# A change to a kernel

A Trainium2 kernel in raw Bass. Each change is traced through the code before it is run; then its result is given, and at the end why.

## The inputs

From the reference program:

~~~python
D_MODEL = 1024
BATCH = 1
SEQ = 256
DEPTH = 2
N_A_LAYERS = DEPTH // 2
N_B_LAYERS = DEPTH - N_A_LAYERS
D_RNN = D_MODEL
LRU_BLOCKS = 4
LRU_BLOCK_W = D_RNN // LRU_BLOCKS
CONV_W = 4
LRU_C = 8.0
N_HEADS = 8
HEAD_DIM = D_MODEL // N_HEADS
ROT_DIM = HEAD_DIM // 4
ROPE_THETA = 500000.0
MOBA_BLOCK = 256
MOBA_TOPK = 3
Q_CHUNK = 64
N_EXPERTS = 64
N_GROUPS = 8
TOPK_GROUPS = 4
TOPK_EXPERTS = 8
D_EXPERT = 256
D_SHARED = 256
ROUTED_SCALE = 2.5
MOE_ROW_BLOCK = 256
PLE_DIM = 256
DN_ALPHA = (2 * DEPTH) ** 0.25
DN_BETA = (8 * DEPTH) ** -0.25
LN_EPS = 1e-5
kernel_name = 'yoco_rglru_moba_moe_deepnorm'
~~~

The reference program's inputs, by name, type and shape:

~~~text
x: float32 [1, 256, 1024]
p: float32 [2, 1, 256, 256]
ln_g: float32 [2, 2, 1024]
ln_b: float32 [2, 2, 1024]
a_w_in: float32 [1, 1024, 2048]
a_b_in: float32 [1, 2048]
a_conv_w: float32 [1, 4, 1024]
a_conv_b: float32 [1, 1024]
a_gate_a_w: float32 [1, 4, 256, 256]
a_gate_a_b: float32 [1, 4, 256]
a_gate_i_w: float32 [1, 4, 256, 256]
a_gate_i_b: float32 [1, 4, 256]
a_lambda: float32 [1, 1024]
a_w_out: float32 [1, 1024, 1024]
kv_ln_g: float32 [1024]
kv_ln_b: float32 [1024]
w_kv: float32 [1024, 2048]
b_w_q: float32 [1, 1024, 1024]
b_w_o: float32 [1, 1024, 1024]
router_w: float32 [2, 1024, 64]
router_b: float32 [2, 64]
exp_w_gate: float32 [2, 64, 1024, 256]
exp_w_up: float32 [2, 64, 1024, 256]
exp_w_down: float32 [2, 64, 256, 1024]
sh_w_gate: float32 [2, 1024, 256]
sh_w_up: float32 [2, 1024, 256]
sh_w_down: float32 [2, 256, 1024]
ple_w: float32 [2, 256, 1024]
ple_gate_w: float32 [2, 1024, 1024]
~~~

## The kernel

This version passes the check below. Parts that the changes do not touch are left out, as marked.

~~~python
from contextlib import ExitStack
import numpy as np
import concourse.bass as bass
from concourse import mybir
F32 = mybir.dt.float32
F32R = mybir.dt.float32r
BF16 = mybir.dt.bfloat16
I32 = mybir.dt.int32
ALU = mybir.AluOpType
ACT = mybir.ActivationFunctionType
AX_X = mybir.AxisListType.X
P = 128
D = 1024
KC = D // P
T = 256
TC = T // P
HALF = 512
# ... lines 18 to 20 left out
NE, NG, EPG = 64, 8, 8
TOPG, TOPE = 4, 8
DE = 256
FC = DE // P
ROUTED_SCALE = 2.5
PLE = 256
LAYERS = 2
ALPHA = float((2 * LAYERS) ** 0.25)
LN_EPS = 1e-5
KV_NORM = 2
LRU_C = 8.0
SCALE = float(DH) ** -0.5
CAP = 64
NJ = T // CAP
OVER = 32
NCOL = NJ * NE + 1
# ... lines 37 to 62 stand in the diff
TABLE = 4 + OVER + 8
NITER_MIN = 1
NITER_MAX = 1 + OVER // 4
AWAY = 1000.0
UNIT = 2048
# ... lines 68 to 70 left out
GU = KC * 2 * DE
C_ID, C_IOTA, C_ROPE = 0, P, P + CAP
# ... lines 73 to 83 left out
def build(nc, xt_d, x_d, pt_d, cst_d, cstb_d, chan_d, rows_d, tab_d, win_d, gates_d, wout_d, shared_d,
          router_d, experts_d, ple_d, pgate_d, wkv_d, wq_d, wo_d, out_d):
    ctx = ExitStack()
    with ctx:
# ... lines 88 to 98 left out
        x_res = sb("x_res", [P, TC, D])
# ... lines 100 to 102 left out
        xT = sb("xT", [P, KC, T])
        ptk = sb("ple_in", [P, 2, T])
        cst = sb("cst", [P, C_N])
        chan = sb("chan", [P, V_N])
        rb = sb("router_bias", [P, LAYERS, NE])
# ... lines 108 to 115 left out
        tab = sb("tab", [1, LAYERS, 4, TABLE], I32)
        order = sb("order", [1, LAYERS, NE], I32)
# ... lines 118 to 134 left out
        oh = cut_split("onehot", [P, TC, 2 * P])
        ohw = cut(TC * P).rearrange("p (c s) -> p c s", c=TC)
# ... lines 137 to 175 left out
        PS = ctx.enter_context(nc.psum_tensor("ps", [P, 8, HALF], F32))
        ident = cst[:, C_ID:C_ID + P]
# ... lines 178 to 186 left out
        out_s = sem("out_stored")
        names = {}
        def S(name):
            if name not in names:
                names[name] = sem(name)
            return names[name]
# ... lines 193 to 197 left out
        def E(s):
            if s == 5:
                return flat
            u = 15 if s == 6 else 3 * s
            return W[:, u:u + 3, :].rearrange("p a n -> p (a n)")
# ... lines 203 to 210 left out
        def planned_after(L):
            planned(f"ple_{L}", 3)
            for i in range(4):
                planned(f"pg{i}_{L}", 4 + i)
            planned(f"ln2_{L}", 11)
        def planned_shared(L):
            for i in range(3):
                planned(f"sh{i}_{L}", 3 * SHARED_SLOT + i)
# ... lines 219 to 231 left out
        def kmajor(name):
            return unit(name).rearrange("p (k n) -> p k n", k=2)
        def arrived(eng, name):
            u, n = loaded_at[name]
            eng.wait_ge(unit_sem[u], n)
        def mix_bank(L, c, h):
            return (2 * c + h) ^ (2 * L)
        def half(h):
            return slice(h * HALF, h * HALF + HALF)
        def own(c):
            return slice(c * P, c * P + P)
        def link(eng, s, counter, ins):
            counter[0] += 1
            ins.then_inc(s, 1)
# ... lines 246 to 248 left out
        def _(sp):
            def load(name, src):
                sp.dma_start(unit(name), src).then_inc(unit_sem[loaded_at[name][0]], 16)
            def gate_up(L, p, src):
                sp.dma_start(E(SLOT_OF[p])[:, 0:GU], src[:, 0:GU]).then_inc(S(f"gu{p // 2 % 4}_loaded_{L}"), 16)
            def down(L, p, src):
                sp.dma_start(E(SLOT_OF[p])[:, GU:EXPERT], src[:, GU:EXPERT]).then_inc(S(f"down{p // 2 % 4}_loaded_{L}"), 16)
            def expert(L, p):
                gate_up(L, p, experts_d[L, p])
                down(L, p, experts_d[L, p])
            def chosen(L, e):
                return experts_d[L, bass.ds(e, 1)].rearrange("a p n -> (a p) n")
            for j in range(2):
                sp.dma_start(xT[:, 4 * j:4 * j + 4, :], xt_d[:, 4 * j:4 * j + 4, :]).then_inc(S(f"xT{j}_loaded"), 16)
# ... lines 263 to 267 left out
            load("gates1", gates_d[1])
            for i in range(4, 8):
                load(f"win{i}", win_d[i])
            for i in range(4):
                load(f"wout{i}", wout_d[i])
# ... lines 273 to 295 stand in the diff
                n = sp.value_load(tab[0:1, L, 0, TABLE - 1:TABLE], min_val=NITER_MIN, max_val=NITER_MAX)
                with sp.Fori(0, n) as i:
                    for b in range(2):
                        ps = [sp.value_load(tab[0:1, L, 1, bass.ds(i * 4 + 2 * b + s, 1)], min_val=0, max_val=NE - 1)
                              for s in range(2)]
# ... lines 301 to 308 stand in the diff
                            down(L, TAIL + 2 * b + s, chosen(L, es[s]))
                sp.wait_ge(S(f"down_mm_{L}"), 2 * IN_GROUP[TAIL - 1] + 2)
                load(f"ple_{L}", ple_d[L])
                for i in range(4):
                    load(f"pg{i}_{L}", pgate_d[L, i])
# ... lines 314 to 320 stand in the diff
            gate_up(0, 4, experts_d[0, 4])
            n = expert_loop(0)
            for i in range(3):
                load(f"wk{i}", wkv_d[0, i])
            last = sp.value_load(tab[0:1, 0, 0, TABLE - 2:TABLE - 1], min_val=NITER_MIN - 1, max_val=NITER_MAX - 1)
            sp.wait_ge(S("down_mm_0"), last * 4 + (2 * GROUPS + 2))
# ... lines 327 to 332 left out
            sp.wait_ge(S("down_mm_0"), n * 4 + 2 * GROUPS)
            for i in range(1, 4):
                load(f"wv{i}", wkv_d[1, i])
            sp.wait_ge(S("ple_mm"), 1)
            sp.wait_ge(S("pgate_mm"), TC * 2)
            for i in range(4):
# ... lines 339 to 363 stand in the diff
                return nc.tensor.matmul(out, lhsT, rhs, start=first, stop=last, skip_group_check=shared_bank)
            def bank(b, n=HALF):
                return PS[:, b, 0:n]
            for b in range(KC):
                if b < 2:
                    pe.wait_ge(S(f"win0_{b}_loaded"), 16)
                elif b % 2 == 0:
                    arrived(pe, f"win{b // 2}")
# ... lines 372 to 374 left out
                for k in range(KC):
                    if b == 0 and k % 4 == 0:
                        pe.wait_ge(S(f"xT{k // 4}_loaded"), 16)
                    m = mm(bank(4 + b % 4, T), w[:, b % 2, k, :], xT[:, k, :], k == 0, k == KC - 1)
                m.then_inc(S("xb_mm"), 1)
            def gates(b):
                if b == 0:
                    arrived(pe, "gates0")
                    arrived(pe, "gates1")
# ... lines 384 to 387 left out
                for g in range(2):
                    w = unit(f"gates{g}").rearrange("p (n c d) -> p n c d", n=4, c=2)
                    for cc in range(2):
                        m = mm(PS[:, b % 4, g * T:g * T + T], w[:, n, cc, dc * P:dc * P + P],
                               xc[:, 2 * n + cc, :], cc == 0, cc == 1)
                m.then_inc(S("gate_mm"), 1)
            def y_block(b):
                if b % 2 == 0:
                    arrived(pe, f"win{4 + b // 2}")
# ... lines 397 to 401 left out
                for k in range(KC):
                    m = mm(bank(4 + b % 4, T), w[:, b % 2, k, :], xT[:, k, :], k == 0, k == KC - 1)
# ... lines 404 to 409 left out
            def mix(L, c, h):
                lhs, name = (yv, "wout") if L == 0 else (oT, "wo")
                if c == 0 and h == 0:
                    for i in range(4):
                        arrived(pe, f"{name}{i}")
                for k in range(KC):
# ... lines 416 to 419 left out
                    m = mm(bank(mix_bank(L, c, h)), lhs[:, k, own(c)], kmajor(f"{name}{k // 2}")[:, k % 2, half(h)],
                           k == 0, k == KC - 1)
                m.then_inc(S("mix_mm"), 1)
            def turn(src, c, b, done, ready=None, count=0):
                for j in range(2):
                    if ready:
                        pe.wait_ge(S(ready), count + j)
                    for k in range(4):
# ... lines 428 to 433 stand in the diff
                    for k in range(KC):
                        m = mm(PS[:, 4 + 2 * c, 0:NE], xT[:, k, own(c)], routw[:, k, L * NE:L * NE + NE], k == 0, k == KC - 1)
                    m.then_inc(S("logit_mm"), 1)
                def residual(c, h):
                    mm(bank(2 * c + h), cst[:, C_AI:C_AI + P], x_res[:, c, half(h)], True, False, True)
                def sort():
                    pe.wait_ge(S("placed"), L + 1)
                    pe.wait_ge(S("rank_t_out"), L + 1)
                    for j in range(2):
                        mm(PS[:, 7, j * P:j * P + P], mwT[:, j * P:j * P + P], place, True, True)
                    mm(PS[:, 7, 2 * P:2 * P + NE], crep, place[:, 0:NE], True, True)
                    mm(PS[0:1, 7, 2 * P + NE:3 * P], cst[:, C_CM + 3:C_CM + 4], place[:, 0:NE], True, True
                       ).then_inc(S("sorted_mm"), 1)
                def gather(q, bank_no):
                    for kk in range(2):
                        k = 2 * q + kk
                        for j, part in enumerate((x_hi, x_lo)):
                            for c in range(TC):
                                m = mm(PS[:, bank_no, kk * 2 * P:(kk + 1) * 2 * P], part[:, c, k * P:k * P + P],
                                       oh[:, c, :], j == 0 and c == 0, j == 1 and c == TC - 1)
                    m.then_inc(S(f"gather_mm_{L}"), 1)
                def scatter(c, last):
                    for j, part in enumerate((y_hi, y_lo)):
                        for h in range(2):
                            m = mm(bank(2 * c + h), ohT[:, own(c)], part[:, half(h)], False, last and j == 1, True)
                    m.then_inc(S(f"scatter_mm_{L}"), 1)
                mix(L, 0, 0)
                mix(L, 0, 1)
                mix(L, 1, 0)
                turn(x_res, 0, 4, "xT_mm", "x1_out", 4 * L + 1)
# ... lines 464 to 471 stand in the diff
                residual(1, 1)
                pe.wait_ge(S("picked"), TC * (L + 1))
                for c in range(TC):
                    for cc in range(c + 1):
                        mm(PS[:, 4, c * NE:c * NE + NE], upper_b if cc == c else ones_b, selb[:, cc, 0, :],
                           cc == 0, cc == c)
                for cc in range(TC):
                    mm(PS[:, 4, TC * NE:TC * NE + NE], ones_b, selb[:, cc, 0, :], cc == 0, cc == TC - 1)
                for cc in range(TC):
                    m = mm(PS[:, 4, 2 * P:3 * P], selb[:, cc, :, :].rearrange("p a e -> p (a e)"), ones_b,
                           cc == 0, cc == TC - 1)
# ... lines 483 to 492 stand in the diff
                nc.tensor.transpose(PS[:, 4, P:2 * P], w8.rearrange("p c e -> p (c e)"), ident
                                    ).then_inc(S("rank_t_mm"), 1)
                def overflow():
                    pe.wait_ge(S("over"), 1 * L + 1)
                    pe.wait_ge(S(f"turned_{L}"), 4)
# ... lines 498 to 504 stand in the diff
                        pe.wait_ge(S(f"hidT_{L}"), g)
                        pe.wait_ge(S(f"turned_{L}"), g)
                        for q in range(4):
                            if q >= 2:
                                pe.wait_ge(S(f"gathered_{L}"), it * 4 + (q - 1))
                            gather(q, 6 + q % 2)
                    for j, n in loads:
                        pe.wait_ge(S(f"gu{j}_loaded_{L}"), n)
# ... lines 513 to 523 stand in the diff
                                   E(slot)[:, k * 2 * DE:(k + 1) * 2 * DE], k == 0, k == KC - 1, True)
                    m.then_inc(S(f"gu_mm_{L}"), 1)
                    if not first:
                        pe.wait_ge(S(f"y_out_{L}"), g * 2)
                    if next_gather:
                        pe.wait_ge(S(f"onehot_{L}"), it + 2)
                        gather(0, 4)
                        gather(1, 5)
# ... lines 532 to 534 left out
                    if next_gather:
                        for q in (2, 3):
                            pe.wait_ge(S(f"gathered_{L}"), it * 4 + (3 + q))
                            gather(q, 2 + q)
                    pe.wait_ge(S(f"hidden_{L}"), g + 1)
                    for f in range(FC):
                        m = nc.tensor.transpose(PS[:, 6, f * P:f * P + P], hh[:, f * P:f * P + P], ident)
# ... lines 542 to 545 left out
                    for c in range(TC):
                        m = nc.tensor.transpose(PS[:, 7, (2 + c) * P:(3 + c) * P], ohw[:, c, :], ident)
                    m.then_inc(S(f"turn_mm_{L}"), 1)
                    for j, n in loads:
                        pe.wait_ge(S(f"down{j}_loaded_{L}"), n)
                    if shared:
                        arrived(pe, f"sh2_{L}")
                    pe.wait_ge(S(f"hidT_{L}"), g + 1)
                    if next_gather:
                        pe.wait_ge(S(f"gathered_{L}"), it * 4 + 8)
                    for h in range(2):
                        for f in range(FC):
                            for s, slot in enumerate(slots):
                                r = s * rows
                                m = mm(PS[r:r + rows, 4 + h, :], hT[:, f, r:r + rows],
                                       E(slot)[:, GU + f * D + h * HALF:GU + f * D + h * HALF + HALF],
                                       f == 0, f == FC - 1, True)
                        m.then_inc(S(f"down_mm_{L}"), 1)
                for g in range(GROUPS):
                    ps = range(STARTS[g], STARTS[g + 1])
                    expert_group(g, g // 2, g % 2, [SLOT_OF[p] for p in ps] or [SHARED_SLOT],
                                 [(p // 2 % 4, 32 * (p // 8) + 32) for p in ps[::2]], g == 0,
                                 next_gather=g % 2 == 1 and g < GROUPS - 1, shared=SIZES[g] == 0)
                    if g == 3:
                        overflow()
                pe.wait_ge(S("table"), L + 1)
                n = pe.value_load(tab[0:1, L, 0, TABLE - 1:TABLE], min_val=NITER_MIN, max_val=NITER_MAX)
# ... lines 573 to 600 stand in the diff
                pgate(0, 0)
                turn(x_res, 1, 2, "xT_mm", "x2_out", 4 * L + 3)
                pgate(0, 1)
                pe.wait_ge(S("xT_out"), 12 * L + 4 + 4)
                pgate(1, 0)
                if L == 0:
                    turn(x_res, 0, 0, "xT_mm", "x_out", 1)
                    pe.wait_ge(S("norm_z"), 1)
                    turn(z, 0, 4, "hT_mm")
                pgate(1, 1)
            moe(0)
            after(0)
            def project(lhs, name, c, h, b, done, ks=range(KC)):
                for k in ks:
                    m = mm(bank(b), lhs[:, k, own(c)], kmajor(f"{name}{k // 2}")[:, k % 2, half(h)], k == 0, k == KC - 1)
                if KC - 1 in ks:
# ... lines 617 to 620 left out
            for i in range(4):
                arrived(pe, f"wk{i}")
# ... lines 623 to 625 left out
            turn(x_res, 1, 2, "xT_mm", "x_out", 3)
# ... lines 627 to 634 left out
            for i in range(4):
                arrived(pe, f"wq{i}")
            project(xT, "wq", 0, 0, 4, "q_mm")
            heads(1, 2, "k_rope", 4)
            project(xT, "wq", 0, 1, 5, "q_mm")
            project(xT, "wq", 1, 0, 6, "q_mm")
            heads(0, 4, "q_rope", 2)
            project(xT, "wq", 1, 1, 7, "q_mm")
            def values_in(h, c, ks):
                project(hkT, "wv", c, h, 2 * h + c, "v_mm", ks)
            def head_scores(h):
# ... lines 646 to 648 left out
                mm(PS[:, b, 0:P], qT[:, h, 0:P], kT[:, h, 0:P], True, False, True)
                mm(PS[:, b, 0:P], ident_b, causal_b, False, True, True)
                mm(PS[:, b, P:3 * P], qT[:, h, P:T], kT[:, h, :], True, False, True)
                mm(PS[:, b, 2 * P:3 * P], ident_b, causal_b, False, True, True).then_inc(S("score_mm"), 1)
            def head_turn(h):
# ... lines 654 to 657 left out
                for j in range(3):
                    m = nc.tensor.transpose(PS[:, b, j * P:j * P + P], prob[:, h % 2, j * P:j * P + P], ident)
# ... lines 660 to 712 left out
        def _(act):
            def a(out, in_, f, **kw):
                return nc.scalar.activation(out, in_, f, **kw)
            act.dma_start(chan[:, :], chan_d).then_inc(S("chan_loaded"), 16)
            act.dma_start(rb[:, :, :], rows_d[8 * D:8 * D + LAYERS * NE].rearrange("(a l e) -> a l e", a=1, l=LAYERS)
                          .broadcast_to([P, LAYERS, NE])).then_inc(small, 16)
# ... lines 719 to 727 left out
            for b in range(KC):
                act.wait_ge(S("xb_mm"), b + 1)
# ... lines 730 to 733 left out
            for b in range(KC):
                act.wait_ge(S("gate_mm"), b + 1)
                a(th[:, b, :], PS[:, b % 4, 0:T], ACT.Sigmoid, bias=chan[:, V_GA + b:V_GA + b + 1]
                  ).then_inc(S("gate_out"), 1)
                a(ig[:, b, :], PS[:, b % 4, T:2 * T], ACT.Sigmoid, bias=chan[:, V_GI + b:V_GI + b + 1]
# ... lines 739 to 752 left out
            def deviation(q, c):
                act.wait_ge(S("norm_var"), TC * q + c + 1)
                a(lnv[:, c, 0:1], mv[:, c, 1:2], ACT.Sqrt, bias=eps[:, 0:1]).then_inc(S("norm_sd"), 1)
            def copy_xT(n, c, b):
                for j in range(2):
                    act.wait_ge(S("xT_mm"), 4 * n + 2 * c + j + 1)
                    a(xT[:, 4 * j:4 * j + 4, own(c)], PS[:, b + j, :].rearrange("p (k s) -> p k s", k=4), ACT.Copy
                      ).then_inc(S("xT_out"), 1)
            def moe(L):
                def rounded(c):
# ... lines 763 to 765 left out
                    a(x_hi[:, c, :], x_res[:, c, :], ACT.Copy).then_inc(S("x_hi"), 1)
                def scores(c):
                    act.wait_ge(S("logit_mm"), 2 * L + c + 1)
                    a(score[:, c, :], PS[:, 4 + 2 * c, 0:NE], ACT.Sigmoid).then_inc(S("scored"), 1)
# ... lines 770 to 773 left out
                scores(0)
                copy_xT(3 * L, 1, 6)
                rounded(1)
                scores(1)
                a(warm[:, 0:1], eps[:, 0:1], ACT.Silu)
# ... lines 779 to 785 stand in the diff
                a(mwT, PS[:, 4, 0:2 * P], ACT.Copy).then_inc(S("rank_t_out"), 1)
                def expert_group(g, it, b, first=False, own_gather=False, next_gather=False):
                    if own_gather:
                        for q in range(4):
                            act.wait_ge(S(f"gather_mm_{L}"), it * 4 + (1 + q))
                            gathered(q, 6 + q % 2)
                    act.wait_ge(S(f"gu_mm_{L}"), g + 1)
                    if not first:
                        act.wait_ge(S(f"hidden_{L}"), g)
                    a(sg, PS[:, 6, 0:DE], ACT.Silu).then_inc(S(f"silu_{L}"), 1)
                    if next_gather:
                        for q in range(4):
                            act.wait_ge(S(f"gather_mm_{L}"), it * 4 + (5 + q))
                            gathered(q, 4 + q % 2)
                    act.wait_ge(S(f"turned_{L}"), g + 1)
                    for h in range(2):
                        act.wait_ge(S(f"down_mm_{L}"), g * 2 + h + 1)
                        a(y_hi[:, half(h)], PS[:, 4 + h, :], ACT.Copy, scale=wslot[:, 0:1]
                          ).then_inc(S(f"y_hi_{L}"), 1)
                for g in range(GROUPS):
                    expert_group(g, g // 2, g % 2, g == 0, next_gather=g % 2 == 1 and g < GROUPS - 1)
                    if g == 5:
                        act.wait_ge(S("table"), 1 * L + 1)
                        act.dma_start(ptk[:, :, :], pt_d[:, L]).then_inc(S("ple_in"), 16)
                n = act.value_load(tab[0:1, L, 0, TABLE - 1:TABLE], min_val=NITER_MIN, max_val=NITER_MAX)
                with act.Fori(0, n) as i:
# ... lines 812 to 819 stand in the diff
                deviation(3 * L + 1, 1)
                gate(L, 0, 0)
                copy_xT(3 * L + 1, 1, 2)
                gate(L, 0, 1)
            moe(0)
            after(0)
            def kv_gain(c, b):
                for k in range(KC):
                    if k % 4 == 0:
                        act.wait_ge(S("hT_mm"), 2 * c + k // 4 + 1)
                    a(hkT[:, k, own(c)], PS[:, b + k // 4, (k % 4) * P:(k % 4 + 1) * P], ACT.Identity,
                      scale=chan[:, V_KG + k:V_KG + k + 1], bias=chan[:, V_KB + k:V_KB + k + 1]).then_inc(S("hT_out"), 1)
            def tokens_out(n, mm_done, done, c, h, b):
                act.wait_ge(S(mm_done), n)
                a(tokm[:, c, half(h)], PS[:, b, :], ACT.Copy).then_inc(S(done), 1)
            def heads_out(n, dst, c, b, done):
                act.wait_ge(S("heads_mm"), n)
                a(dst[:, 0:4, own(c)], PS[:, b, :].rearrange("p (k s) -> p k s", k=4), ACT.Copy).then_inc(S(done), 1)
            def values_out(n, h, c):
                act.wait_ge(S("v_mm"), n)
                a(vt[:, c, half(h)], PS[:, 2 * h + c, :], ACT.Copy).then_inc(S("v_out"), 1)
# ... lines 841 to 905 left out
        def _(pool):
# ... lines 907 to 913 left out
        def _(dve):
            count = [0]
            def step(ins):
                link(dve, chain, count, ins)
# ... lines 918 to 933 left out
            for b in range(KC):
# ... lines 935 to 938 left out
                for k in range(1, 4):
                    w = chan[:, V_CW + 8 * k + b:V_CW + 8 * k + b + 1]
                    ins = v.scalar_tensor_tensor(xc[:, b, :], x4[:, k:k + T], w, xc[:, b, :], ALU.mult, ALU.add)
                    if k < 3:
                        step(ins)
                    else:
                        ins.then_inc(S("conv"), 1)
# ... lines 946 to 953 left out
            def recur(j):
# ... lines 955 to 959 left out
                for b in range(4 * j, 4 * j + 4):
                    ins = v.tensor_tensor_scan(xc[:, b, :], th[:, b, :], sq[:, b, :], 0.0, ALU.mult, ALU.add)
# ... lines 962 to 969 left out
            def half_stats(c, h, src):
                v.bn_stats(stats[:, c, h, :], src[:, c, half(h)]).then_inc(chain, 1)
                count[0] += 1
            def variance(q, c):
                dve.wait_ge(chain, count[0])
                v.bn_aggr(mv[:, c, :], stats[:, c, :, :].rearrange("p a b -> p (a b)")).then_inc(S("norm_var"), 1)
                dve.wait_ge(S("norm_var"), TC * q + c + 1)
# ... lines 977 to 989 left out
            def residual(c, h, b, z):
                step(v.scalar_tensor_tensor(z[:, c, half(h)], x_res[:, c, half(h)], ALPHA, PS[:, b, :],
                                            ALU.mult, ALU.add))
                half_stats(c, h, z)
            def moe(L):
# ... lines 995 to 1001 left out
                def route(c):
                    dve.wait_ge(S("scored"), 2 * L + c + 1)
                    step(v.tensor_tensor(choice[:, c, :], score[:, c, :], rb[:, L, :], ALU.add))
                    for g in range(NG):
                        ins = v.max(m8[:, c, g, :], choice[:, c, g * EPG:g * EPG + EPG])
# ... lines 1007 to 1044 left out
                for c in range(TC):
                    ins = matches(oh[:, c, :], rank0[:, c, :], 4, CAP)
                ins.then_inc(S(f"onehot_{L}"), 1)
# ... lines 1048 to 1050 left out
                for c in range(TC):
                    ins = v.tensor_scalar(w8[:, c, :], w8[:, c, :], wsum[:, c, 1:2], ROUTED_SCALE, ALU.mult, ALU.mult)
# ... lines 1053 to 1055 left out
                v.scalar_tensor_tensor(krow, PS[:, 4, TC * NE:TC * NE + NE], float(NE), cst[:, C_KEY:C_KEY + NE],
                                       ALU.mult, ALU.add).then_inc(S("counted"), 1)
                dve.wait_ge(chain, count[0])
                step(v.scalar_tensor_tensor(sortv[:, 0:1], crep[:, 0:1], cst[:, C_CM:C_CM + 1], cst[:, C_CM + 1:C_CM + 2],
                                            ALU.mult, ALU.add))
                dve.wait_ge(S("counted"), L + 1)
                step(v.tensor_scalar(below, krow, sortv[:, 0:1], None, ALU.is_lt))
                step(v.tensor_reduce(sortv[:, 1:2], below, AX_X, ALU.add))
# ... lines 1064 to 1066 left out
                for c in range(TC):
                    ins = v.tensor_tensor(rankt[:, c, 0:NOBLK].rearrange("p (j e) -> p j e", j=NJ),
# ... lines 1069 to 1071 left out
                v.tensor_scalar(order[0:1, L, :], PS[0:1, 7, 2 * P + NE:3 * P], 0.0, None, ALU.add).then_inc(S("ordered"), 1)
                step(v.tensor_scalar(ovr[:, 1, 0:NE], PS[:, 7, 2 * P:2 * P + NE], AWAY, None, ALU.add))
                dve.wait_ge(S("ordered"), L + 1)
                def overflow_blocks():
# ... lines 1076 to 1079 left out
                    step(v.tensor_tensor_scan(ovr[:, 1, :], onesr[:, :], ovr[:, 0, :], 0.0, ALU.mult, ALU.add))
# ... lines 1081 to 1087 left out
                    step(v.tensor_reduce(ovs[:, 1:2], gtmp[:, 0, 0, :], AX_X, ALU.add))
                    v.tensor_scalar(tab[0:1, L, 0, TABLE - 1:TABLE], ovs[0:1, 1:2], float(NITER_MIN), None, ALU.add)
                    v.tensor_scalar(tab[0:1, L, 0, TABLE - 2:TABLE - 1], ovs[0:1, 1:2], float(NITER_MIN - 1), None, ALU.add)
                def overflow_table():
                    dve.wait_ge(S("over_mm"), 1 * L + 1)
                    step(v.tensor_scalar(tab[0:1, L, 0, 4:4 + OVER], PS[0:1, 7, 0:OVER], float(NOBLK), None, ALU.add))
                    v.tensor_scalar(tab[0:1, L, 1, 4:4 + OVER], tab[0:1, L, 0, 4:4 + OVER], NE - 1, None,
                                    ALU.bitwise_and).then_inc(S("table"), 1)
                def expert_group(g, it, first, gather_hots, weighted, hots_last=False):
                    if gather_hots and not hots_last:
                        dve.wait_ge(S(f"gather_mm_{L}"), it * 4 + 4)
                        gather_hots().then_inc(S(f"onehot_{L}"), 1)
                    if not first:
                        dve.wait_ge(S(f"turn_mm_{L}"), g)
                    weighted().then_inc(S(f"weighted_{L}"), 1)
                    dve.wait_ge(S(f"silu_{L}"), g + 1)
                    v.tensor_tensor(hh, sg, PS[:, 6, DE:2 * DE], ALU.mult).then_inc(S(f"hidden_{L}"), 1)
                    dve.wait_ge(S(f"turn_h_{L}"), g + 1)
                    v.tensor_copy(hT.rearrange("p f s -> p (f s)"), PS[:, 6, 0:DE]).then_inc(S(f"hidT_{L}"), 1)
                    dve.wait_ge(S(f"turn_mm_{L}"), g + 1)
                    v.tensor_reduce(wslot[:, 0:1], PS[:, 7, DE:DE + T], AX_X, ALU.max)
                    v.tensor_scalar(ohT[:, :], PS[:, 7, DE:DE + T], 0.0, None, ALU.is_gt
                                    ).then_inc(S(f"turned_{L}"), 1)
                    for h in range(2):
                        dve.wait_ge(S(f"y_hi_{L}"), g * 2 + h + 1)
                        v.scalar_tensor_tensor(y_lo[:, half(h)], PS[:, 4 + h, :], wslot[:, 0:1],
                                               y_hi[:, half(h)].bitcast(F32), ALU.mult, ALU.subtract
                                               ).then_inc(S(f"y_out_{L}"), 1)
                    if hots_last:
                        dve.wait_ge(S(f"gather_mm_{L}"), it * 4 + 4)
                        gather_hots().then_inc(S(f"onehot_{L}"), 1)
# ... lines 1119 to 1139 stand in the diff
                        for c in range(TC):
                            ins = v.tensor_tensor(ohw[:, c, :].rearrange("p (s r) -> p s r", s=size),
                                                  ohw[:, c, :].rearrange("p (s r) -> p s r", s=size),
                                                  wgtt[:, c, lo:hi].unsqueeze(2).broadcast_to([P, size, rows]), ALU.mult)
                        return ins
                    expert_group(g, g // 2, g == 0, hots if g % 2 == 0 else None, weighted)
# ... lines 1146 to 1150 left out
                n = dve.value_load(tab[0:1, L, 0, TABLE - 1:TABLE], min_val=NITER_MIN, max_val=NITER_MAX)
                def column(row, at, top):
                    return dve.value_load(tab[0:1, L, row, bass.ds(at, 1)], min_val=0, max_val=top)
                with dve.Fori(0, n) as i:
                    for b in range(2):
                        def hots():
                            cols = [column(0, i * 4 + (4 + s), NOBLK) for s in range(4)]
                            for s in range(4):
                                for c in range(TC):
                                    ins = v.tensor_scalar(oh[:, c, s * CAP:s * CAP + CAP], iota,
                                                          rankt[:, c, bass.ds(cols[s], 1)], None, ALU.is_equal)
                            return ins
                        def weighted():
                            cols = [column(0, i * 4 + (2 * b + s), NOBLK) for s in range(2)]
                            ps = [column(1, i * 4 + (2 * b + s), NE - 1) for s in range(2)]
                            for s in range(2):
                                for c in range(TC):
                                    ins = v.tensor_scalar(ohw[:, c, s * CAP:s * CAP + CAP], iota,
# ... lines 1169 to 1182 stand in the diff
                    for h in range(2):
                        v.bn_stats(stats[:, c, h, :], PS[:, 2 * c + h, :]).then_inc(chain, 1)
                        count[0] += 1
                    arrived(dve, f"ln2_{L}")
                    norm(3 * L + 1, c, "x2_out", PS[:, 2 * c:2 * c + 2, :].rearrange("p a n -> p (a n)"), z,
                         unit(f"ln2_{L}"), (S(f"scatter_mm_{L}"), n * 4 + 2 * GROUPS))
                for c in range(TC):
                    for h in range(2):
                        gated(L, c, h)
                        if L == 0:
                            dve.wait_ge(S("x_out"), 2 * c + h + 1)
                            half_stats(c, h, x_res)
                    if L == 0:
# ... lines 1196 to 1198 left out
                        v.tensor_scalar(z[:, c, :], x_res[:, c, :], mv[:, c, 0:1], lnv[:, c, 1:2], ALU.subtract, ALU.mult
                                        ).then_inc(S("norm_z"), 1)
                        for j in range(2):
                            dve.wait_ge(S("xT_mm"), 8 + 2 * c + j + 1)
                            v.tensor_copy(xT[:, 4 * j:4 * j + 4, own(c)],
# ... lines 1204 to 1208 left out
            def rope(copied, done, c, h, b):
                t = 2 * c + h
                src = PS[:, b, :].rearrange("p (h d) -> p h d", d=DH)
                dst = tokm[:, c, half(h)].rearrange("p (h d) -> p h d", d=DH)
# ... lines 1213 to 1224 left out
                v.tensor_tensor(dst[:, :, 0:ROT], ropet[:, 0], ropet[:, 1], ALU.add).then_inc(S(done), 1)
            def heads_out(n, dst, c, b, done):
                dve.wait_ge(S("heads_mm"), n)
                v.tensor_copy(dst[:, 4:8, own(c)], PS[:, b, :].rearrange("p (k s) -> p k s", k=4)).then_inc(S(done), 1)
# ... lines 1229 to 1256 left out
def constants():
# ... lines 1258 to 1280 left out
    own = p[:, None] // NE == np.arange(2 * NE)[None, :] // NE
# ... lines 1282 to 1293 left out
    for i in range(NITER_MAX):
        for b in range(2):
            freed = GROUPS + 2 * (i - 1) + b + 1 if i else FREED_BY[TAIL + 2 * b + 1] + 1
# ... lines 1297 to 1301 left out
def kernel(x, p, ln_g, ln_b, a_w_in, a_b_in, a_conv_w, a_conv_b, a_gate_a_w, a_gate_a_b, a_gate_i_w,
# ... lines 1303 to 1321 left out
    gu = experts[..., :GU].reshape(LAYERS, NE, P, KC, 2, DE)
# ... lines 1323 to 1325 left out
    shared = np.stack([np.concatenate([
# ... lines 1327 to 1356 left out
~~~

## The check

Each version is built for the chip and then run in the instruction-level simulator with its race detector on. The run must end, and the outputs must be finite and agree with the reference within bounds. A version can fail by a data race, a semaphore race, a deadlock, NaN or inf, wrong values, a read of memory that it has not written, or a refusal by the build. The simulator fills memory that was never written with NaN and refuses most reads of bytes that still belong to an earlier tile.

## Change 1, to the kernel above

~~~diff
--- before.py
+++ after.py
@@ -37,26 +37,28 @@
 NOBLK = NJ * NE
 FIXED = 6
 SLOTS = 7
-SHARED_AT = 10
-SIZES = [0 if g in (SHARED_AT, SHARED_AT + 1) else 4 if g in (3, 5, 8, 13, 17, 21) else 2 for g in range(26)]
+SHARED_AT = (10, 14)
+SIZES = [0 if g in SHARED_AT else 4 if g in (3, 5, 8, 13, 19, 25) else 2 for g in range(26)]
 GROUPS = len(SIZES)
 STARTS = [sum(SIZES[:g]) for g in range(GROUPS + 1)]
 TAIL = STARTS[GROUPS]
 IN_GROUP = [g for g in range(GROUPS) for _ in range(SIZES[g])]
 ITERS = GROUPS // 2
-assert TAIL == NE - 4 and GROUPS % 2 == 0 and SHARED_AT % 2 == 0
+assert TAIL == NE - 4 and GROUPS % 2 == 0
 def ring():
-    slots, freed, freed_by = [2, 3, 0, 6, 5, 1], [], []
+    slots, freed, freed_by = [1, 2, 3, 0, 5, 6], [], []
     for g in range(GROUPS):
         for p in range(STARTS[g], STARTS[g + 1]):
             if p >= FIXED:
                 slots.append(freed[p - FIXED])
             freed.append(slots[p])
             freed_by.append(g)
-        if g == SHARED_AT + 1:
+        if g == SHARED_AT[1]:
             freed.append(SHARED_SLOT)
             freed_by.append(g)
     return slots + freed[TAIL - FIXED:NE - FIXED], [-1] * FIXED + freed_by[:NE - FIXED]
+PIECES = {(L, c, h): [(2 * c + h, 0, HALF)] for L in range(LAYERS) for c in range(TC) for h in range(2)}
+PIECES[1, 1, 1] = [(3, 0, HALF // 2), (0, HALF // 2, HALF // 2)]
 SHARED_SLOT = 4
 SLOT_OF, FREED_BY = ring()
 assert sorted(SLOT_OF[TAIL:TAIL + 2]) == [0, 4] and sorted(SLOT_OF[TAIL + 2:]) == [5, 6]
@@ -273,23 +275,24 @@
             sp.dma_start(cst[:, :], cst_d).then_inc(small, 16)
             sp.dma_start(bconst[:, :, :], cstb_d).then_inc(small, 16)
             sp.dma_start(x_res[:, :, :], x_d).then_inc(x_in, 16)
+            expert(0, 5)
+            sp.wait_ge(S("xb_mm"), KC)
             expert(0, 3)
-            sp.wait_ge(S("xb_mm"), KC)
-            expert(0, 2)
             sp.wait_ge(S("gate_mm"), KC)
-            expert(0, 5)
+            expert(0, 0)
             sp.wait_ge(S("yb_mm"), 6)
-            expert(0, 0)
+            expert(0, 1)
             def expert_loop(L):
                 sp.wait_ge(S("sorted_mm"), L + 1)
                 down(L, 4, experts_d[L, 4])
                 sp.wait_ge(S("ordered"), L + 1)
-                for q in range(FIXED, TAIL, 2):
-                    es = [sp.value_load(order[0:1, L, p:p + 1], min_val=0, max_val=NE - 1) for p in (q, q + 1)]
-                    for p, e in zip((q, q + 1), es):
+                for g in range(FIXED // 2, GROUPS):
+                    ps = range(STARTS[g], STARTS[g + 1])
+                    es = [sp.value_load(order[0:1, L, p:p + 1], min_val=0, max_val=NE - 1) for p in ps]
+                    for p, e in zip(ps, es):
                         sp.wait_ge(S(f"gu_mm_{L}"), FREED_BY[p] + 1)
                         gate_up(L, p, chosen(L, e))
-                    for p, e in zip((q, q + 1), es):
+                    for p, e in zip(ps, es):
                         sp.wait_ge(S(f"down_mm_{L}"), 2 * FREED_BY[p] + 2)
                         down(L, p, chosen(L, e))
                 sp.wait_ge(S("table"), L + 1)
@@ -301,8 +304,10 @@
                         es = [sp.value_load(order[0:1, L, bass.ds(q, 1)], min_val=0, max_val=NE - 1) for q in ps]
                         freed = sp.value_load(tab[0:1, L, 2, bass.ds(i * 2 + b, 1)], min_val=1, max_val=4 * NE)
                         sp.wait_ge(S(f"gu_mm_{L}"), freed)
-                        for s in range(2):
-                            gate_up(L, TAIL + 2 * b + s, chosen(L, es[s]))
+                        for name, ks in ((f"gu{(TAIL // 2 + b) % 4}", 0), (f"gu_rest{b}", GU // 2)):
+                            for s in range(2):
+                                sp.dma_start(E(SLOT_OF[TAIL + 2 * b + s])[:, ks:ks + GU // 2],
+                                             chosen(L, es[s])[:, ks:ks + GU // 2]).then_inc(S(f"{name}_loaded_{L}"), 16)
                         freed = sp.value_load(tab[0:1, L, 3, bass.ds(i * 2 + b, 1)], min_val=1, max_val=4 * NE)
                         sp.wait_ge(S(f"down_mm_{L}"), freed)
                         for s in range(2):
@@ -314,7 +319,7 @@
                 load(f"ln2_{L}", rows_d[(4 * L + 2) * D:(4 * L + 4) * D].rearrange("(a l) -> a l", a=1).broadcast_to([P, 2 * D]))
                 return n
             sp.wait_ge(S("mix_mm"), 2 * TC)
-            expert(0, 1)
+            expert(0, 2)
             for i in range(3):
                 load(f"sh{i}_0", shared_d[0, i])
             sp.wait_ge(S("x1_out"), 2 * TC)
@@ -339,25 +344,26 @@
                 load(f"wo{i}", wo_d[i])
             sp.wait_ge(S("k_mm"), TC * 2)
             sp.wait_ge(S("x2_out"), TC * 2)
-            expert(1, 1)
+            expert(1, 2)
             sp.wait_ge(S("q_mm"), TC * 2)
             for i in range(3):
                 load(f"sh{i}_1", shared_d[1, i])
             sp.wait_ge(S("v_mm"), TC * 2)
-            expert(1, 2)
             expert(1, 3)
+            expert(1, 5)
             sp.wait_ge(S("value_mm"), NH)
             gate_up(1, 4, experts_d[1, 4])
             sp.wait_ge(S("mix_mm"), 4 + 2 * TC)
             expert(1, 0)
-            expert(1, 5)
+            expert(1, 1)
             expert_loop(1)
             for c in range(TC):
                 for h in range(2):
-                    sp.wait_ge(S("x_out"), 4 + 2 * c + h + 1)
-                    sp.dma_start(out_d[0, P * c:P * c + P, HALF * h:HALF * h + HALF],
-                                 x_res[:, c, HALF * h:HALF * h + HALF]).then_inc(out_s, 16)
-            sp.wait_ge(out_s, 16 * TC * 2)
+                    for j, (b, i, w) in enumerate(PIECES[1, c, h]):
+                        sp.wait_ge(S("x_out"), 4 + 2 * c + h + 1 + j)
+                        sp.dma_start(out_d[0, P * c:P * c + P, HALF * h + i:HALF * h + i + w],
+                                     x_res[:, c, HALF * h + i:HALF * h + i + w]).then_inc(out_s, 16)
+            sp.wait_ge(out_s, 16 * (TC * 2 + 1))
         @block.tensor
         def _(pe):
             def mm(out, lhsT, rhs, first, last, shared_bank=False):
@@ -428,6 +434,10 @@
                         m = nc.tensor.transpose(PS[:, b + j, k * P:k * P + P],
                                                 src[:, c, (4 * j + k) * P:(4 * j + k + 1) * P], ident)
                     m.then_inc(S(done), 1)
+            def ple(L, c, h):
+                for k in range(2):
+                    m = mm(bank(4 + 2 * c + h), ptk[:, k, own(c)], kmajor(f"ple_{L}")[:, k, half(h)], k == 0, k == 1)
+                return m
             def moe(L):
                 def router(c):
                     pe.wait_ge(S("xT_out"), 12 * L + 2 * c + 2)
@@ -464,8 +474,9 @@
                 mix(L, 1, 1)
                 pe.wait_ge(S("router_loaded"), 16 * (L + 1))
                 router(0)
+                pe.wait_ge(S("norm_var"), TC * 3 * L + TC)
+                residual(0, 0)
                 turn(x_res, 1, 6, "xT_mm", "x1_out", 4 * L + 3)
-                residual(0, 0)
                 router(1)
                 residual(0, 1)
                 residual(1, 0)
@@ -483,10 +494,10 @@
                 m.then_inc(S("rank_mm"), 1)
                 pe.wait_ge(S("x_lo"), 2 * L + TC)
                 pe.wait_ge(S(f"onehot_{L}"), 1)
-                gather(0, 5)
-                gather(1, 7)
-                gather(2, 6)
-                pe.wait_ge(S(f"gathered_{L}"), 1)
+                gather(0, 6)
+                gather(1, 5)
+                gather(2, 7)
+                pe.wait_ge(S(f"gathered_{L}"), 2)
                 gather(3, 5)
                 pe.wait_ge(S("counted"), L + 1)
                 nc.tensor.transpose(PS[:, 4, 0:P], mrep.rearrange("p c e -> p (c e)"), ident)
@@ -498,7 +509,7 @@
                     mm(PS[0:1, 7, 0:OVER], ovs[0:OVER, 0:1], ident[0:OVER, 0:OVER], True, True
                        ).then_inc(S("over_mm"), 1)
                 def expert_group(g, it, b, slots, loads, first=False, own_gather=False, next_gather=False,
-                                 shared=False):
+                                 shared=False, rest=None):
                     rows = P // len(slots)
                     if own_gather:
                         pe.wait_ge(S(f"onehot_{L}"), it + 1)
@@ -513,11 +524,13 @@
                     if shared:
                         arrived(pe, f"sh0_{L}")
                         arrived(pe, f"sh1_{L}")
-                    if b == 0:
-                        pe.wait_ge(S(f"gathered_{L}"), it * 4 + 4)
                     for k in range(KC):
                         if first and k == 4:
                             sort()
+                        if rest and k == KC // 2:
+                            pe.wait_ge(S(f"gu_rest{rest[0]}_loaded_{L}"), rest[1])
+                        if b == 0 and k % 2 == 0:
+                            pe.wait_ge(S(f"gathered_{L}"), it * 4 + max(k // 2 + 1, 3 if own_gather else 1))
                         for s, slot in enumerate(slots):
                             r = b * P + s * rows
                             m = mm(PS[s * rows:s * rows + rows, 6, :], xg[:, k, r:r + rows],
@@ -573,28 +586,28 @@
                 with pe.Fori(0, n) as i:
                     for b in range(2):
                         expert_group(i * 2 + (GROUPS + b), i + ITERS, b, SLOT_OF[TAIL + 2 * b:TAIL + 2 * b + 2],
-                                     [((TAIL // 2 + b) % 4, i * 32 + (32 * ((TAIL // 2 + b) // 4) + 32))], own_gather=b == 0)
+                                     [((TAIL // 2 + b) % 4, i * 32 + (32 * ((TAIL // 2 + b) // 4) + 32))], own_gather=b == 0,
+                                     rest=(b, i * 32 + 32))
+                arrived(pe, f"ple_{L}")
+                pe.wait_ge(S("ple_in"), 16 * L + 16)
+                ple(L, 1, 0)
                 pe.wait_ge(S(f"y_out_{L}"), n * 4 + 2 * GROUPS)
                 pe.wait_ge(S(f"turned_{L}"), n * 2 + GROUPS)
                 for c in range(TC):
                     scatter(c, True)
             def after(L):
-                def ple(c, h):
-                    for k in range(2):
-                        m = mm(bank(4 + 2 * c + h), ptk[:, k, own(c)], kmajor(f"ple_{L}")[:, k, half(h)], k == 0, k == 1)
-                    return m
                 def pgate(c, h):
-                    for k in range(KC):
-                        m = mm(bank(2 * c + h), xT[:, k, own(c)], kmajor(f"pg{k // 2}_{L}")[:, k % 2, half(h)],
-                               k == 0, k == KC - 1)
-                    m.then_inc(S("pgate_mm"), 1)
-                arrived(pe, f"ple_{L}")
-                pe.wait_ge(S("ple_in"), 16 * L + 16)
-                ple(0, 0)
-                ple(0, 1)
-                ple(1, 0)
+                    for b, i, n in PIECES[L, c, h]:
+                        if b != 2 * c + h:
+                            pe.wait_ge(S("pgate"), 4 * L + b + 1)
+                        for k in range(KC):
+                            m = mm(bank(b, n), xT[:, k, own(c)],
+                                   kmajor(f"pg{k // 2}_{L}")[:, k % 2, h * HALF + i:h * HALF + i + n], k == 0, k == KC - 1)
+                        m.then_inc(S("pgate_mm"), 1)
+                ple(L, 0, 0)
+                ple(L, 0, 1)
                 turn(x_res, 0, 0, "xT_mm", "x2_out", 4 * L + 1)
-                ple(1, 1).then_inc(S("ple_mm"), 1)
+                ple(L, 1, 1).then_inc(S("ple_mm"), 1)
                 for i in range(4):
                     arrived(pe, f"pg{i}_{L}")
                 pe.wait_ge(S("xT_out"), 12 * L + 4 + 2)
@@ -779,7 +792,7 @@
                 def gathered(q, bank_no):
                     a(xg[:, 2 * q:2 * q + 2, :].rearrange("p k s -> p (k s)"), PS[:, bank_no, :], ACT.Copy
                       ).then_inc(S(f"gathered_{L}"), 1)
-                for q, b in enumerate((5, 7, 6, 5)):
+                for q, b in enumerate((6, 5, 7, 5)):
                     act.wait_ge(S(f"gather_mm_{L}"), q + 1)
                     gathered(q, b)
                 act.wait_ge(S("rank_t_mm"), L + 1)
@@ -812,8 +825,9 @@
                     for b in range(2):
                         expert_group(i * 2 + (GROUPS + b), i + ITERS, b, own_gather=b == 0)
             def gate(L, c, h):
-                act.wait_ge(S("pgate_mm"), 4 * L + 2 * c + h + 1)
-                a(z[:, c, half(h)], PS[:, 2 * c + h, :], ACT.Sigmoid).then_inc(S("pgate"), 1)
+                for j, (b, i, n) in enumerate(PIECES[L, c, h]):
+                    act.wait_ge(S("pgate_mm"), 4 * L + 2 * c + h + 1 + j)
+                    a(z[:, c, h * HALF + i:h * HALF + i + n], PS[:, b, 0:n], ACT.Sigmoid).then_inc(S("pgate"), 1)
             def after(L):
                 deviation(3 * L + 1, 0)
                 copy_xT(3 * L + 1, 0, 0)
@@ -1119,21 +1133,21 @@
                 def group_at(g):
                     start, size = (STARTS[g], SIZES[g]) if g < GROUPS else (TAIL + 2 * (g - GROUPS), 2)
                     return start, start + size, size, P // size if size else P
-                def one_hots(out, c, b, g):
+                def one_hots(out, c, g):
                     lo, hi, size, rows = group_at(g)
                     if size:
                         return matches(out, rankt[:, c, lo:hi], size, rows)
-                    return v.tensor_scalar(out, ident, float(c == b), None, ALU.mult)
+                    return v.tensor_scalar(out, ident, float(c == SHARED_AT.index(g)), None, ALU.mult)
                 for g in range(GROUPS):
                     def hots():
                         for b in range(2):
                             for c in range(TC):
-                                ins = one_hots(oh[:, c, b * P:b * P + P], c, b, g + 2 + b)
+                                ins = one_hots(oh[:, c, b * P:b * P + P], c, g + 2 + b)
                         return ins
                     def weighted():
                         lo, hi, size, rows = group_at(g)
                         for c in range(TC):
-                            ins = one_hots(ohw[:, c, :], c, g % 2, g)
+                            ins = one_hots(ohw[:, c, :], c, g)
                         if not size:
                             return ins
                         step(ins)
@@ -1169,14 +1183,15 @@
                                                           rankt[:, c, bass.ds(cols[s], 1)],
                                                           wgtt[:, c, bass.ds(ps[s], 1)], ALU.is_equal, ALU.mult)
                             return ins
-                        expert_group(i * 2 + (GROUPS + b), i + ITERS, False, hots if b == 0 else None, weighted,
-                                     hots_last=b == 0)
+                        expert_group(i * 2 + (GROUPS + b), i + ITERS, False, hots if b == 1 else None, weighted,
+                                     hots_last=b == 1)
                 return n
             def gated(L, c, h):
-                dve.wait_ge(S("pgate"), 4 * L + 2 * c + h + 1)
-                step(v.tensor_tensor(z[:, c, half(h)], z[:, c, half(h)], PS[:, 4 + 2 * c + h, :], ALU.mult))
-                v.tensor_tensor(x_res[:, c, half(h)], x_res[:, c, half(h)], z[:, c, half(h)], ALU.add
-                                ).then_inc(S("x_out"), 1)
+                for j, (b, i, n) in enumerate(PIECES[L, c, h]):
+                    cols = slice(h * HALF + i, h * HALF + i + n)
+                    dve.wait_ge(S("pgate"), 4 * L + 2 * c + h + 1 + j)
+                    step(v.tensor_tensor(z[:, c, cols], z[:, c, cols], PS[:, 4 + 2 * c + h, i:i + n], ALU.mult))
+                    v.tensor_tensor(x_res[:, c, cols], x_res[:, c, cols], z[:, c, cols], ALU.add).then_inc(S("x_out"), 1)
             def after(L, n):
                 for c in range(TC):
                     dve.wait_ge(S(f"scatter_mm_{L}"), n * 4 + (2 * GROUPS - 2 + c + 1))
~~~

### Trace

1. The hunks, in order.
- Plan: `SHARED_AT` becomes (10, 14), four-expert groups become 3, 5, 8, 13, 19, 25, `ring()` starts at [1,2,3,0,5,6], and `PIECES` is new.
- SP: preload order, a loop by group, tail gate/up loads cut in two with new semaphores `gu_rest{b}_loaded_{L}`, and the output stores in pieces.
- PE: `residual(0, 0)` earlier behind `norm_var`; first gathers in banks 6, 5, 7, 5; `gathered` waits spread over k; `ple(L, 1, 0)` earlier (bank 6); `pgate` in pieces.
- ACT: the matching banks and pieces.
- DVE: `one_hots` by group, tail `hots` moved to b==1, `gated` in pieces.

2. Plan arithmetic. Two groups of 0, six of 4 and eighteen of 2 give 60 = NE-4. STARTS: g3=6, g5=12, g8=20, g10=26, g13=30, g14=34, g18=40, g19=42, g25=56. All are even, so no pair p//2 is split. Up to p=39 the slots have period 6: 1,2,3,0,5,6. After g14, `freed` index 34 is slot 4, so p=40 takes slot 4, p=41 takes slot 5 (from p=34), p=42 slot 6, and p=53..59 take 0,4,5,6,1,2,3. The tail takes `freed[54:58]`, the slots of p=53..56: 0, 4, 5, 6. Both asserts hold, and `SHARED_SLOT` is defined before `ring()` is called.

3. Do preloads still land in slots that are free? Slot 6 was old p3 and is now p5; slot 0 old p2, now p3; slot 1 old p5, now p0; slot 2 old p0, now p1; slot 3 old p1, now p2; slot 5 stays p4. In layer 0 `expert(0, 5)`, then `xb_mm` and `expert(0, 3)`, `gate_mm` and `expert(0, 0)`, `yb_mm` and `expert(0, 1)`, `mix_mm` and `expert(0, 2)` hit the same slots behind the same waits. In layer 1 the sets also agree; only slots 1 and 2 swap order, both after `mix_mm`. Closed.

4. Can the loop by group deadlock, or mix counts on `gu{j}`? p=6..9 wait for g0, g0, g1, g1; p=15 for p=9 in g3; p=30..33 for g9, g9, g11, g11; p=40 for g14, p=41 for g15; p=56..59 for g21, g22, g22, g23. Every freeing group is earlier than the group loaded, and its own loads are already issued. The pair p, p+1 shares a semaphore with p+8: p+8 is loaded after the group of p+2 (later on, p+1, or g14 for p=40) has finished gate/up, hence after PE has waited for the earlier count. Empty groups give empty lists. No cycle and no ambiguous wait.

5. The tail. First-trip freeing counts from `FREED_BY[TAIL + 2 * b + 1] + 1` are 25 and 26: slots 0, 4 are freed by g23, g24 and slots 5, 6 by g24, g25. The first halves add 32 to gu2 or gu3, where PE waits `i * 32 + 256`; seven pairs before give 224. The other halves add 32 per trip to `gu_rest{b}`, waited as `i * 32 + 32` at k == 4. GU/2 = 2048 = 4·512 columns, exactly k=0..3. A later trip loads only after `gu_mm`, so after that wait. After the loop, ple, pg and ln2 use units 3..7 and 11, which are slots 1, 2, 3, last used in g25 and guarded by down_mm 52.

6. Shared expert. Both shared groups are even, so both use b=0. `SHARED_AT.index(g)` gives c=0 for g=10 and c=1 for g=14; `hots` at g=8 and g=12 fills columns 0..127 with the identity of that chunk, and `weighted` does likewise. Slot 4 is reloaded only after gu_mm 15. For group 26 and 27 `group_at` gives size 2, so `index` is not called there.

7. Early `residual(0, 0)` writes bank 0; in layer 1 bank 0 holds mix (1,0). Is DVE done with it? `norm_var` count 6·L+2 is set by `bn_aggr` of c=1, behind `dve.wait_ge(chain, count[0])`, after the residuals read that bank. Layer 1 expects 8; norms 0, 1, 2 gave 6. x_res chunk 0 was covered by the earlier turn's `x1_out` waits. Closed.

8. First gathers. Bank 6 held logits of c=1, read by `scores(1)`; PE has waited `picked`, which follows routing of both chunks. (The line that increments it is left out; the old order also reused bank 6 behind it.) The bank 5 rewrite waits `gathered` 2, and ACT's second copy is the bank-5 one. Gate/up writes bank 6 from k=0 after `gathered` 1, which is the bank-6 copy. xg chunks 2q, 2q+1 are awaited at k=2q.

9. Suspicion: `sort()` at k == 4 writes bank 7 before the wait for `gathered` 3; could ACT still be reading q=2 there? `sort` waits `rank_t_out`, whose ACT instruction comes after all four copies. The Trainium skill calls ScalarE a strict FIFO, and the kernel already lets a later increment cover an earlier instruction (`wslot` under `turned`). Closed.

10. In the tail the own gathers use banks 6, 7, 6, 7. The k=0 wait is `max(1, 3)`, so the second bank-6 copy is finished; k=6 waits 4 before anything writes bank 7. In static groups past the first, the earlier wait `it * 4 + 8` already covers everything.

11. Tail `hots` at b==1. `onehot` reaches 1+13 = 14 before the tail, and trip i adds one. Trip i+1 on PE waits i+15, met at the end of trip i's b=1 on DVE, which needs only PE work issued before. `gather_mm` 56+4i is trip i's own gather. No cycle.

12. Early `ple(L, 1, 0)` writes bank 6. The last group's down matmuls waited `hidT`, DVE's last read of bank 6; ACT's silu read came before `hidden`. Banks 4, 5, 7 are written only after the `y_out` and `turned` waits. Its weights wait only on SP's tail and down_mm, all issued; ptk was requested at g == 5.

13. Pieces. Layer 1, (1,1): bank 3 columns 0..255, then bank 0 columns 0..255. The bank 0 piece waits `pgate` 5, ACT's read of (0,0). pgate_mm reaches 9; ACT waits 8 and 9; DVE waits pgate 8 and 9, reading bank 7 at i; SP waits x_out 8 and 9; out_s is 16·5 for five stores. Layer 0 keeps four of each.

14. Weighing up. No printed line fails. The riskiest new access is the sort's write of bank 7, closed by `pe.wait_ge(S("rank_t_out"), L + 1)`. What remains is how left-out lines place experts into the moved 32-row groups; the printed lines give no fault. A pass is forecast.

Verdict before the run: it passes the check (chance of passing: 82 in 100).

### Result

The version passed the check. It also gave the right result on a Trainium2 chip.

## Why change 1 passed

A near version failed with a data race:

~~~text
PsumBankConflict: PSUM bank conflict (core 0): Activation READ(ps) and the earlier PE WRITE(ps) both use PSUM bank 6, partitions 0-31, and nothing orders them: the earlier instruction is PE instruction #274 and engine Activation is only synchronized with PE instructions through #259.
Prior Instruction I-3432 :  PE Matmult wait:S[gathered_0]>=2 out=[dt.float32@ps_set+3072:[[4096, 64], [1, 512]]] in=[dt.float32@weights_set+7168:[[36864, 128], [1, 512]], dt.float32@xT_set+512:[[2048, 128], [1, 64]]] start_tensor_calc=False stop_tensor_calc=False tile_size=(128, 64) tile_position=(0, 0) 
[cut]
~~~

From that version to this one:

~~~diff
--- before.py
+++ after.py
@@ -495,8 +495,8 @@
                 pe.wait_ge(S("x_lo"), 2 * L + TC)
                 pe.wait_ge(S(f"onehot_{L}"), 1)
-                gather(0, 5)
-                gather(1, 7)
-                gather(2, 6)
-                pe.wait_ge(S(f"gathered_{L}"), 1)
+                gather(0, 6)
+                gather(1, 5)
+                gather(2, 7)
+                pe.wait_ge(S(f"gathered_{L}"), 2)
                 gather(3, 5)
                 pe.wait_ge(S("counted"), L + 1)
@@ -531,5 +531,5 @@
                             pe.wait_ge(S(f"gu_rest{rest[0]}_loaded_{L}"), rest[1])
                         if b == 0 and k % 2 == 0:
-                            pe.wait_ge(S(f"gathered_{L}"), it * 4 + (k // 2 + 1))
+                            pe.wait_ge(S(f"gathered_{L}"), it * 4 + max(k // 2 + 1, 3 if own_gather else 1))
                         for s, slot in enumerate(slots):
                             r = b * P + s * rows
@@ -793,5 +793,5 @@
                     a(xg[:, 2 * q:2 * q + 2, :].rearrange("p k s -> p (k s)"), PS[:, bank_no, :], ACT.Copy
                       ).then_inc(S(f"gathered_{L}"), 1)
-                for q, b in enumerate((5, 7, 6, 5)):
+                for q, b in enumerate((6, 5, 7, 5)):
                     act.wait_ge(S(f"gather_mm_{L}"), q + 1)
                     gathered(q, b)
~~~

The easiest place to break is bank 6 at the first gate/up. The diff drops the blanket `pe.wait_ge(S(f"gathered_{L}"), it * 4 + 4)` and waits piece by piece, while every gate/up matmul, k=0 included, writes `PS[..., 6, :]`.

The near version staged the third first gather (q=2) in bank 6 and let k=0 start at `gathered` 1 and k=2 at 2. Nothing then held the matmuls of k=0 to k=3 behind ACT's third copy; the first waits that did stood at k=4. The message shows that state: a 64-row PE matmul waiting `gathered_0>=2` wrote bank 6, while ACT, synchronized with PE only through #259, read it; the earlier PE write is #274. The message does not print the ACT instruction, but in the code the q=2 copy is ACT's only read of bank 6 between `gathered` 2 and the Silu, and the Silu waits for `gu_mm`.

Here `gather(0, 6)` with `(6, 5, 7, 5)` makes the bank-6 copy the first, so the k=0 wait for 1 covers it. The bank-5 copy is second, so bank 5 is rewritten after `gathered` 2. In the tail the own gathers use 6, 7, 6, 7, so q=2 is again in bank 6, and `max(k // 2 + 1, 3 if own_gather else 1)` waits for it; the near version's tail was exposed too (not run). The rule, one bank and 32-partition quadrant for one engine at a time, is in the message and the Trainium skill's PSUM page.

The trace in hindsight. The forecast was right. Step 8 decided it: gate/up writes bank 6 only after `gathered` 1, now the bank-6 copy, and the bank-5 rewrite waits 2. Step 10 closed the tail with `max(1, 3)`. Recounts agree: tail slots 0, 4, 5, 6; freeing counts 25 and 26; `gu` 256 over 224; `norm_var` 8; `onehot` 14; `gather_mm` 56+4i; five stores. Step 8 also leaned on the left-out line that increments `picked`, and step 14 left open how left-out lines place experts in the moved groups; the pass settles both for this input. The accepted order in step 9, a later ACT increment covering earlier copies, drew no complaint from the detector, and the chip result was right.

To carry over. When one wait for all copies is split into a wait per piece, check which PSUM bank each pending copy still reads, not only which piece of data the next matmul needs, and do it for each path (first group, tail) with its own bank order.
